# A change to a kernel

A Trainium2 kernel in raw Bass. Each change is traced through the code before it is run; then its result is given, and at the end why.

## The inputs

From the reference program:

~~~python
D_MODEL = 1024
BATCH = 1
SEQ = 512
DEPTH = 1
ATT_HEADS = 8
ATT_HEAD_DIM = 64
IDX_HEADS = 8
IDX_HEAD_DIM = 64
TOPK_MAX = 256
Q_BLOCK = 128
RET_HEADS = 4
RET_HEAD_DIM = 128
RET_CHUNK = 128
ROPE_THETA = 10000.0
ATT_WIDTH = ATT_HEADS * ATT_HEAD_DIM
RET_WIDTH = RET_HEADS * RET_HEAD_DIM
MIX_WIDTH = ATT_WIDTH + RET_WIDTH
IN_SPLITS = (ATT_WIDTH, ATT_WIDTH, ATT_WIDTH, IDX_HEADS * IDX_HEAD_DIM, IDX_HEAD_DIM, IDX_HEADS,
             RET_WIDTH, RET_WIDTH, RET_WIDTH, RET_WIDTH)
IN_WIDTH = sum(IN_SPLITS)
N_GROUPS = 4
EXPERTS_PER_GROUP = 8
N_EXPERTS = N_GROUPS * EXPERTS_PER_GROUP
EXPERT_TOPK = 2
D_EXPERT = 256
N_MOD = 6
EPS = 1e-6
kernel_name = 'hybrid_dsa_retention_hmoe_block'
_drawn_inputs = setup_inputs
def setup_inputs(seed: int = 0) -> dict:
    key = jax.random.key(seed)
    ks = jax.random.split(key, 20)
    f32 = jnp.float32
    nrm = lambda k, shape, s: jax.random.normal(k, shape, f32) * s
    L = DEPTH
    x = jax.random.normal(ks[0], (BATCH, SEQ, D_MODEL), f32)
    c = jax.random.normal(ks[1], (BATCH, D_MODEL), f32)
    positions = (jax.random.randint(ks[2], (BATCH, 1), 0, 1024) + jnp.arange(SEQ)[None, :]).astype(jnp.int32)
    return {
        'x': x,
        'c': c,
        'positions': positions,
        'g_pre_mix': 1.0 + nrm(ks[3], (L, D_MODEL), 0.05),
        'w_ada': nrm(ks[4], (L, D_MODEL, N_MOD * D_MODEL), 0.5 * D_MODEL ** -0.5),
        'b_ada': nrm(ks[5], (L, N_MOD * D_MODEL), 0.02),
        'w_in': nrm(ks[6], (L, D_MODEL, IN_WIDTH), D_MODEL ** -0.5),
        'w_out': nrm(ks[7], (L, MIX_WIDTH, D_MODEL), MIX_WIDTH ** -0.5),
        'g_post_mix': 1.0 + nrm(ks[8], (L, D_MODEL), 0.05),
        'g_pre_ffn': 1.0 + nrm(ks[9], (L, D_MODEL), 0.05),
        'w_group': nrm(ks[10], (L, D_MODEL, N_GROUPS), D_MODEL ** -0.5),
        'b_group': nrm(ks[11], (L, N_GROUPS), 0.01),
        'w_expert': nrm(ks[12], (L, D_MODEL, N_EXPERTS), D_MODEL ** -0.5),
        'b_expert': nrm(ks[13], (L, N_EXPERTS), 0.01),
        'w_gate_exp': nrm(ks[14], (L, N_EXPERTS, D_MODEL, D_EXPERT), D_MODEL ** -0.5),
        'w_up_exp': nrm(ks[15], (L, N_EXPERTS, D_MODEL, D_EXPERT), D_MODEL ** -0.5),
        'w_down_exp': nrm(ks[16], (L, N_EXPERTS, D_EXPERT, D_MODEL), D_EXPERT ** -0.5),
        'g_post_ffn': 1.0 + nrm(ks[17], (L, D_MODEL), 0.05),
    }
def setup_inputs(seed=0):
    import zlib
    import numpy as np
    out = dict(_drawn_inputs(seed))
    spreads = {}
    factors = {'b_group': 3.057, 'b_expert': 2.802, 'g_post_ffn': 3.832}
    for name, (base, spread) in spreads.items():
        noise = np.random.default_rng([zlib.crc32(name.encode()), seed]).standard_normal(out[name].shape)
        drawn = base * np.exp(spread * noise) if base else spread * noise
        out[name] = __import__('jax').numpy.asarray(drawn.astype(out[name].dtype))
    for name, factor in factors.items():
        out[name] = (out[name] * factor).astype(out[name].dtype)
    return out
~~~

## The kernel

This version passes the check below. Parts that the changes do not touch are left out, as marked.

~~~python
from contextlib import ExitStack
import math
import numpy as np
import concourse.bass as bass
from concourse import mybir
P = 128
D = 1024
S = 512
NB = S // P
KD = D // P
HEADS, DH = 8, 64
RHEADS, RDH = 4, 128
TOPK = min(256, S // 4)
NG, EPG = 4, 8
NE = NG * EPG
# ... lines 16 to 49 left out
AX = mybir.AxisListType.X
# ... lines 51 to 63 left out
C_ID, C_CAUSAL, C_LT, C_ONES, C_FREQ, C_IOTA = 0, 128, 256, 384, 512, 576
# ... lines 65 to 67 left out
C_EPS = C_FIX + NEARLY
# ... lines 69 to 91 left out
class Plan:
    def __init__(self):
        self.bank, self.before, last = {}, {}, {}
        self.tp, self.sc, self.rope, self.unit, self.scores = {}, {}, {}, {}, 0
        self.v = {}
        def use(name, bank, width=1):
            self.bank[name] = bank
            self.before[name] = [last[b] for b in range(bank, bank + width) if b in last]
            for b in range(bank, bank + width):
                last[b] = name
# ... lines 102 to 104 left out
        def score(name, counted=True):
# ... lines 106 to 119 left out
        for n, (s, b) in enumerate(units):
# ... lines 121 to 147 left out
            for u in (a, a + 1):
                if 0 <= u < len(AHEADS):
                    score(("att", u))
# ... lines 151 to 158 left out
            if s in ("ka", "va", "kr") and b == NB - 1:
                m = {"ka": 2, "va": 3, "kr": 4}[s]
                score(("MOD", m, 0), False)
                score(("MOD", m, 1), False)
# ... lines 163 to 167 left out
        score(("MOD", 5, 0), False)
        score(("MOD", 5, 1), False)
# ... lines 170 to 172 left out
        for b in range(NB):
            turn(("rett", b))
        for b in range(NB):
            use(("wout", b), (6, 0)[b % 2], 2)
# ... lines 177 to 183 stand in the diff
    def retention_in(self, h, use):
        for j in range(NB):
            self.sc[("ret", h, j)] = len(self.sc)
            use(("ret", h, j), (4, 5, 2, 3)[j])
# ... lines 188 to 191 left out
def build(nc, t, out):
    plan = Plan()
    steps = plan.steps
    with ExitStack() as ctx:
        def sb(name, words, dt=F32, parts=P):
            return ctx.enter_context(nc.sbuf_tensor(name, [parts, words], dt))
        def sem(name):
            return ctx.enter_context(nc.semaphore(name))
        psum = ctx.enter_context(nc.psum_tensor("psum", [P, 8 * 512], F32))
        ps = [psum[:, i * 512:(i + 1) * 512] for i in range(8)]
        ring = sb("ring", RING * SLOT)
        xs = sb("xs", NB * D)
# ... lines 204 to 207 left out
        rows = sb("rows", 4 * D)
        accB, G1, S2, T2 = (rows[:, i * D:(i + 1) * D] for i in range(4))
        score = sb("score", P * (2 + 3 + 4))
# ... lines 211 to 214 left out
        rb = sb("rb", 36)
# ... lines 216 to 221 left out
        x3 = xs[:, :].rearrange("p (b d) -> p b d", b=NB)
        hT3 = hT[:, :].rearrange("p (k t) -> p k t", k=KD)
        ident = cst[:, C_ID:C_ID + P]
        ones = cst[:, C_ONES:C_ONES + P]
# ... lines 226 to 241 left out
        def chunk(n, cols=512):
            s = n % RING
            return ring[:, s * SLOT:s * SLOT + KD * cols].rearrange("p (k n) -> p k n", k=KD)
        def gate_and_up(s):
            return ring[:, s * SLOT:s * SLOT + 2 * KD * F] if s < RING else rows[:, :]
        def down_rows(s):
            return ring[:, s * SLOT + 2 * KD * F:(s + 1) * SLOT] if s < RING else hT[:, KD * S // 2:KD * S // 2 + KF * D]
        w_router = work[:, 8192:8192 + KD * (NG + NE)].rearrange("p (k n) -> p k n", k=KD)
        def cols(at, n):
# ... lines 251 to 256 stand in the diff
        ssr, rr = cols(100, 16), cols(116, 16)
        nmx, rsum, rinv = cols(132, 2), cols(134, 32).rearrange("p (b h) -> p b h", b=NB), cols(166, 8)
        ssm, rm = cols(174, 4), cols(186, 4)
        ss2, r2 = cols(190, 4), cols(194, 4)
        wts = cols(198, 8).rearrange("p (b j) -> p b j", b=NB)
        ctmp = cols(206, 16)
        modA_s = cols(222, 16)
        yss, yr = cols(238, 4), cols(242, 4)
        over_wt = cols(246, 1)
        top8 = cols(248, 8)
# ... lines 267 to 275 left out
        wout_done = sem("wout_done")
        ang_ready, trig_ready = sem("ang_ready"), sem("trig_ready")
        modA_done, gs_ready = sem("modA_done"), sem("gs_ready")
        unit_done, tp_done, sc_done, o_done = sem("unit_done"), sem("tp_done"), sem("sc_done"), sem("o_done")
        rope_ab, roped = sem("rope_ab"), sem("roped")
        evac = sem("evac")
# ... lines 282 to 284 left out
        mod_done, mod_ready = sem("mod_done"), sem("mod_ready")
# ... lines 286 to 289 left out
        mix_ss, mix_sq, mix_n = sem("mix_ss"), sem("mix_sq"), sem("mix_n")
        res_ready, res_ss, res_sq = sem("res_ready"), sem("res_ss"), sem("res_sq")
        h2_ready = sem("h2_ready")
# ... lines 293 to 295 left out
            sem("oh_ready"), sem("rank_done"), sem("slot_ready"), sem("table_done"), sem("tok_ready"))
        early_ready, early_done, early_tok = sem("early_ready"), sem("early_done"), sem("early_tok")
        router_done = sem("router_done")
        xg_in = [sem(f"xg_in{i}") for i in range(RING)]
# ... lines 300 to 305 stand in the diff
        y_out = [sem("y_out0"), sem("y_out1")]
        y_ss, y_sq, o_add = sem("y_ss"), sem("y_sq"), sem("o_add")
        y_back = [sem(f"y_back{b}") for b in range(NB)]
        o_out = sem("o_out")
        lg_ready, order_ready = sem("lg_ready"), sem("order_ready")
# ... lines 311 to 315 left out
            sem("ov_gu"), sem("ov_exp"), sem("ov_step"), sem("ov_hid"), sem("ov_y"), sem("ov_evA"), sem("ov_evV"),
            sem("ov_ix"), sem("ov_out"))
        g2_in, accB_clear, bias_in = sem("g2_in"), sem("accB_clear"), sem("bias_in")
# ... lines 319 to 324 stand in the diff
        w_out = t["w_out"].rearrange("l (k p) n -> (l p) k n", k=KD)
        w_grp = t["w_group"].rearrange("l (p k) n -> (l p) k n", k=KD)
        w_exp = t["w_expert"].rearrange("l (p k) n -> (l p) k n", k=KD)
# ... lines 328 to 330 left out
        b_ada = t["b_ada"].rearrange("l (m n) -> (l m) n", n=D)
# ... lines 332 to 336 left out
        def bank(use):
            return ps[plan.bank[use]]
        def read_out(use):
            kind = use[0]
            if kind == "x":
                return (x_evA, x_evV)[use[1] % 2], use[1] // 2 + 1
            if use in plan.tp:
                return evac, plan.tp[use] + 1 - KD
            if use in plan.rope:
                return rope_ab, plan.rope[use] + 1
            if use in plan.v:
                return v_ready, plan.v[use] + 1
# ... lines 349 to 355 stand in the diff
                    "reto": lambda: (R_ready, use[1] + 1),
                    "att": lambda: (att_max, use[1] + 1),
                    "atto": lambda: (att_ready, use[1] + 1),
                    "rank": lambda: (early_ready, 1),
                    "wout": lambda: (mix_n, use[1] + 1)}[kind]()
        def take(pe, use):
            for earlier in plan.before[use]:
                pe.wait_ge(*read_out(earlier))
            return ps[plan.bank[use]]
        def used_up(item):
            kind, what = item
            if kind == "ada":
                return ada_done, what + 1
            if kind == "in":
                return unit_done, plan.unit[("unit", what, NB - 1)] + 1
            return wout_done, NB
        def brought(use):
            return evac, plan.tp[use] + 1 - KD
        XG = [work[:, (4 + i) * D:(5 + i) * D] for i in range(RING)]
        XT = [hT[:, i * KD * P:(i + 1) * KD * P].rearrange("p (k c) -> p k c", k=KD) for i in range(2)]
        YO = [work[:, i * D:(i + 1) * D] for i in range(2)]
# ... lines 377 to 380 left out
        YG = [at.rearrange("p (j d) -> p j d", j=2) for at in (work[:, 4 * D:6 * D], work[:, 6 * D:8 * D],
                                                               hT[:, 0:2 * D], hT[:, 2 * D:4 * D])]
# ... lines 383 to 397 left out
        eps = cst[:, C_EPS:C_EPS + 1]
# ... lines 399 to 405 left out
        SMX = [xs[:, i * 512:(i + 1) * 512] for i in range(2)]
        PEX = [xs[:, 1024 + i * 512:1536 + i * 512] for i in range(2)]
        PTS = [retbuf[:, 1536 + i * 512:2048 + i * 512] for i in range(2)]
        NH = len(AHEADS)
# ... lines 410 to 415 stand in the diff
        out_blocks = out.rearrange("a (b p) d -> (a b) p d", p=P)
        def rt(at, n):
            return retbuf[:, at:at + NB * n].rearrange("p (b n) -> p b n", b=NB)
        LG, GMAX, GSUBV, GEXV, GSUM, GTOP = rt(0, 36), rt(144, 1), rt(152, NG), rt(168, NG), rt(184, 1), rt(188, 1)
        GT, GM, SG = rt(192, NG), rt(208, 1), rt(212, NG)
        OH = rt(256, NE)
# ... lines 422 to 424 left out
        OH1, OH2, RANK = rt(704, NE), rt(832, NE), rt(960, NE)
        CNT, OV, BINC, BEX = (retbuf[:, 1088:1120], retbuf[:, 1248:1280], retbuf[:, 1280:1312], retbuf[:, 1312:1344])
        MFL, TMP = rt(1120, NE), rt(1600, NE)
        KEY, PLACE, ROOM, FIRST = (retbuf[:, 1472 + i * NE:1472 + (i + 1) * NE] for i in range(4))
        LATE, BIG, SHIFT, ORDV, EXC = (retbuf[:, 2288 + i * NE:2288 + (i + 1) * NE] for i in range(5))
        TILE, ROW = (retbuf[:, at:at + 2 * NB].rearrange("p (b j) -> p b j", b=NB) for at in (1728, 1736))
        WHERE = retbuf[:, 1744:1744 + 2 * NB].rearrange("p (b j) -> p b j", b=NB)
        OVC = retbuf[:, 1760:1760 + NOV * NE].rearrange("p (o e) -> p o e", o=NOV)
        EO = retbuf[:, 2448:2448 + NOV]
        BEATS = ropebuf[:, 0:NE * NE].rearrange("p (e f) -> p e f", e=NE)
# ... lines 435 to 438 left out
        CUM = retbuf[:, 1344:1472].rearrange("p (b n) -> p b n", b=NB)
# ... lines 440 to 447 left out
        def _(sp):
            sp.dma_start(cst[:, :], t["cst"]).then_inc(cst_in, 16)
            for n, (kind, what) in enumerate(ITEMS):
# ... lines 451 to 453 left out
                if kind == "ada":
                    parts = 2 if n < RING else 1
                    for i in range(parts):
                        ks = slice(i * KD // parts, (i + 1) * KD // parts)
                        sp.dma_start(chunk(n)[:, ks, :],
                                     w_ada[:, ks, what * 512:(what + 1) * 512]).then_inc(
# ... lines 460 to 465 left out
                if (kind, what) == ("ada", 2):
                    sp.dma_start(x3, t["x"].rearrange("a (b p) d -> (a p) b d", p=P)).then_inc(x_in, 16)
# ... lines 468 to 470 left out
            sp.wait_ge(sc_done, plan.sc[("idx",) + IHEADS[-1]] + 1)
            sp.dma_start(w_router[:, :, 0:NG], w_grp).then_inc(router_in, 16)
            sp.dma_start(w_router[:, :, NG:NG + NE], w_exp).then_inc(router_in, 16)
# ... lines 474 to 476 left out
            sp.wait_ge(tp_done, plan.tp[("pt", NH - 1)] + 1)
            sp.wait_ge(it_ready, NB * RHEADS)
            sp.dma_start(x3, t["x"].rearrange("a (b p) d -> (a p) b d", p=P)).then_inc(x_again, 16)
# ... lines 480 to 486 left out
            sp.wait_ge(h2_ready, NB)
# ... lines 488 to 514 left out
        def _(pe):
# ... lines 516 to 528 left out
            def turn(name, b):
# ... lines 530 to 536 left out
                mm.then_inc(tp_done, 1)
# ... lines 538 to 550 left out
            for b in range(NB):
# ... lines 552 to 554 left out
                for k in range(KD - 2):
                    mm = turn_in(k, b)
                    if b == NB - 1:
                        mm.then_inc(tp_done, 1)
            for k in range(KD - 2, KD):
# ... lines 560 to 562 left out
                mm.then_inc(tp_done, 1)
            def mod(m):
                pe.wait_ge(ada_done, 2 * m + 2)
                for n in range(2):
                    o = take(pe, ("MOD", m, n))
                    pe.matmul(o[:, :], ones, accB[:, n * 512:(n + 1) * 512], start=True, stop=True).then_inc(mod_done, 1)
            def idx(b, h):
# ... lines 570 to 572 left out
                pe.wait_ge(*brought(("turn", "qi", b)))
                pe.matmul(o[:, 0:n], qiT[lo:lo + DH, h // 2, b * P:(b + 1) * P], kiT[lo:lo + DH, 0:n],
                          start=True, stop=True).then_inc(sc_done, 1)
            def ret_scores(h):
                if h == 0:
                    pe.wait_ge(*brought(("turn", "kr", NB - 1)))
# ... lines 579 to 592 left out
            def turn_ret(b):
# ... lines 594 to 597 left out
                mm.then_inc(tp_done, 1)
            def att_scores(u):
# ... lines 600 to 603 left out
                pe.wait_ge(*brought(("turn", "qa", b)))
                pe.matmul(o[:, 0:n], qaT[lo:lo + DH, h // 2, b * P:(b + 1) * P], kaT[lo:lo + DH, h // 2, 0:n],
                          start=True, stop=True).then_inc(sc_done, 1)
            def att_turn(u):
                b, h = AHEADS[u]
                o = take(pe, ("pt", u))
# ... lines 610 to 612 left out
                mm.then_inc(tp_done, 1)
            def att_values(u):
                b, h = AHEADS[u]
                if h == 0:
                    take(pe, ("atto", b))
                    pe.wait_ge(v_ready, b + 1)
                o = bank(("atto", b))
                pe.wait_ge(*brought(("pt", u)))
# ... lines 621 to 624 left out
            def turn_att(b):
                o = take(pe, ("attt", b))
                pe.wait_ge(att_ready, b + 1)
                for c in range(4):
                    mm = pe.transpose(o[:, c * P:(c + 1) * P], ato[:, b, c * P:(c + 1) * P], ident)
                mm.then_inc(tp_done, 1)
            def stream(n):
                o = ps[6]
# ... lines 633 to 687 stand in the diff
                o = take(pe, ("rank",))
                pe.matmul(o[:, 0:NB * NE], cst[:, C_LT:C_LT + P], retbuf[:, 256:384], start=True, stop=False)
                pe.wait_ge(oh_ready, 2)
                pe.matmul(o[:, NE:NB * NE], ones, retbuf[:, 1344:1344 + (NB - 1) * NE], start=False, stop=True)
                pe.matmul(o[:, NB * NE:(NB + 1) * NE], ones, CUM[:, NB - 1, :], start=True,
                          stop=True).then_inc(rank_done, 1)
                stream(3)
                pe.wait_ge(early_ready, 1)
                o = take(pe, ("early",))
# ... lines 697 to 700 left out
                stream(5)
            def late_rows():
                pe.wait_ge(slot_ready, 1)
                o = take(pe, ("table",))
# ... lines 705 to 820 left out
        def _(act):
# ... lines 822 to 829 left out
            a.activation(ctmp[:, 0:8], cc, ACT.Exp, scale=-1.0).then_inc(c_exp, 1)
            act.wait_ge(cst_in, 16)
            a.activation(r1, eps.to_broadcast([P, NB]), ACT.Sqrt, bias=eps).then_inc(root_set, 1)
            act.wait_ge(root_set, 1)
            act.wait_ge(x_in, 16)
            for b in range(NB):
                a.activation(xn[:, b, :], x3[:, b, :], ACT.Square, accum_out=ss1[:, b:b + 1]).then_inc(x_ss, 1)
            act.wait_ge(x_ss, NB)
            a.activation(r1, ss1, ACT.Sqrt, bias=eps, scale=1.0 / D).then_inc(x_sq, 1)
            act.wait_ge(x_r, 1)
            for b in range(NB):
                a.activation(xn[:, b, :], x3[:, b, :], ACT.Identity, bias=zero, scale=ss1[:, b:b + 1]).then_inc(x_n, 1)
            def bring(use, dst):
                act.wait_ge(tp_done, plan.tp[use] + 1)
                n = dst.shape[1] if len(dst.shape) == 2 else dst.shape[1] * dst.shape[2]
                src = bank(use)[:, 0:n]
                if len(dst.shape) == 3:
                    src = src.rearrange("p (c t) -> p c t", c=dst.shape[1])
                a.activation(dst, src, ACT.Copy).then_inc(evac, 1)
            act.wait_ge(gs_ready, 2)
            for k in range(0, KD, 2):
                act.wait_ge(tp_done, k + 1)
                a.activation(hT3[:, k, :], bank(("x", k))[:, :], ACT.Identity, bias=sh1[:, k:k + 1],
                             scale=gs1[:, k:k + 1]).then_inc(x_evA, 1)
# ... lines 854 to 856 left out
            act.dma_start(G1, prow(t["g_post_mix"], D)).then_inc(post_in, 16)
            act.dma_start(S2, prow(t["g_pre_ffn"], D)).then_inc(post_in, 16)
            act.dma_start(rb[:, 0:NG], prow(t["b_group"], NG)).then_inc(post_in, 16)
            act.dma_start(rb[:, NG:NG + NE], prow(t["b_expert"], NE)).then_inc(post_in, 16)
            into = {"qi": qiT, "qr": qrT, "kr": krT, "ka": kaT, "qa": qaT}
            for s in steps:
                if s in plan.v:
                    name, b = s[1:]
                    act.wait_ge(unit_done, plan.unit[s] + 1)
                    a.activation((vr if name == "vr" else va)[:, b, :], bank(s)[:, :], ACT.Copy).then_inc(v_ready, 1)
                elif s[0] == "unit" and s[1] == "gr":
                    act.wait_ge(unit_done, plan.unit[s] + 1)
                    a.activation(gr[:, s[2], :], bank(s)[:, :], ACT.Exp, scale=-1.0).then_inc(g_exp, 1)
# ... lines 870 to 875 left out
                elif s[0] == "idx":
                    b, h = s[1:]
                    i, n = IHEADS.index((b, h)), (b + 1) * P
                    act.wait_ge(sc_done, plan.sc[s] + 1)
                    if i >= 2:
                        act.wait_ge(relu_used, i - 1)
                    a.activation(RELU[i % 2][:, 0:n], bank(s)[:, 0:n], ACT.Relu).then_inc(relu_ready, 1)
                elif s[0] == "att":
# ... lines 884 to 887 left out
                    if u >= 2:
                        act.wait_ge(tp_done, plan.tp[("pt", u - 2)] + 1)
                    a.activation(PEX[u % 2][:, 0:n], SMX[u % 2][:, 0:n], ACT.Exp, bias=nmx[:, u % 2:u % 2 + 1],
                                 scale=-1.0, accum_out=rsum[:, b, h:h + 1]).then_inc(att_exp, 1)
                elif s[0] == "pt":
# ... lines 893 to 895 left out
                    bring(s, PTS[u % 2][:, 0:(AHEADS[u][0] + 1) * P])
                elif s[0] == "attt":
                    if s[1] == 0:
                        act.wait_ge(unit_done, len(plan.unit))
                    bring(s, hT3[:, 0:4, s[1] * P:(s[1] + 1) * P])
                elif s[0] == "reto":
                    h = s[1]
                    if h == 0:
                        act.wait_ge(sc_done, plan.sc[("att", NH - 1)] + 1)
                        act.dma_start(G2, prow(t["g_post_ffn"], D)).then_inc(g2_in, 16)
                    act.wait_ge(o_done, NH + h + 1)
                    a.activation(Rsb[:, :, h * RDH:(h + 1) * RDH],
                                 bank(s)[:, :].rearrange("p (b e) -> p b e", b=NB), ACT.Copy).then_inc(R_ready, 1)
                elif s[0] == "RETN":
                    act.wait_ge(ret_ss, RHEADS)
                    a.activation(rr, ssr, ACT.Sqrt, bias=eps, scale=1.0 / RDH).then_inc(ret_sq, 1)
# ... lines 912 to 936 stand in the diff
                    a.activation(P2, DSUB, ACT.Exp).then_inc(d_exped, 1)
            def turned(u):
                if u >= 2:
# ... lines 940 to 944 left out
            def gated(u):
# ... lines 946 to 948 left out
                a.activation(EG[u % 2], ps[GU_BANK[u % 2]][:, 0:F], ACT.Exp, scale=-1.0).then_inc(gu_exp, 1)
# ... lines 950 to 955 left out
            def downed(u):
# ... lines 957 to 961 left out
                a.activation(YO[u % 2][:, 0:512], ps[Y_BANK[(2 * u) % 3]][:, :], ACT.Identity, bias=zero,
                             scale=row_wt[:, u:u + 1]).then_inc(y_evA, 1)
# ... lines 964 to 973 left out
            def overflow(o):
                act.wait_ge(ov_turned, o + 1)
                for q in range(2):
                    ins = a.activation(XT[0][:, 4 * q:4 * q + 4, :],
                                       ps[2 + q][:, :].rearrange("p (k c) -> p k c", k=4), ACT.Copy)
                ins.then_inc(ov_brought, 1)
                act.wait_ge(ov_gu, o + 1)
                a.activation(EG[0], ps[4][:, 0:F], ACT.Exp, scale=-1.0).then_inc(ov_exp, 1)
# ... lines 982 to 985 left out
                a.activation(YO[0][:, 0:512], ps[6][:, :], ACT.Identity, bias=zero, scale=over_wt).then_inc(ov_evA, 1)
            act.wait_ge(y_out[0], 16 * (NU // 2))
            each_overflow(act, overflow)
            a.activation(yr, eps.to_broadcast([P, NB]), ACT.Sqrt, bias=eps).then_inc(tail_root, 1)
# ... lines 990 to 994 left out
            for b in range(NB):
                act.wait_ge(y_sum, b + 1)
                a.activation(JUNK2, YG[b][:, 0, :], ACT.Square, accum_out=yss[:, b:b + 1]).then_inc(y_ss, 1)
                act.wait_ge(y_ss, b + 1)
                a.activation(yr[:, b:b + 1], yss[:, b:b + 1], ACT.Sqrt, bias=eps, scale=1.0 / D).then_inc(y_sq, 1)
        @block.vector
        def _(dve):
            v = nc.vector
            chained = [0]
            def link(ins):
                chained[0] += 1
                ins.then_inc(v_chain, 1)
                dve.wait_ge(v_chain, chained[0])
            def relay(ins, s, n):
                ins.then_inc(s, 1)
                dve.wait_ge(s, n)
# ... lines 1011 to 1016 left out
            def ada(i, piece, pieces):
# ... lines 1018 to 1027 left out
                for k in range(piece * KD // pieces, (piece + 1) * KD // pieces):
                    if m < 2 and k == 0:
                        ins = v.tensor_scalar(acc, w[:, 0, :], sc_[:, 0:1], None, ALU.mult)
                    else:
                        ins = v.scalar_tensor_tensor(out=acc, in0=w[:, k, :], scalar=sc_[:, k:k + 1], in1=acc,
# ... lines 1033 to 1035 left out
                if piece == pieces - 1:
                    ins.then_inc(ada_done, 1)
# ... lines 1038 to 1065 left out
            for k in range(1, KD, 2):
                dve.wait_ge(tp_done, k + 1)
# ... lines 1068 to 1070 left out
            def rotate(s):
# ... lines 1072 to 1075 left out
                dve.wait_ge(unit_done, plan.unit[s] + 1)
# ... lines 1077 to 1081 left out
                for n, tab in enumerate((cosT, sinT)):
                    tb = tab[:, b * 64:(b + 1) * 64].rearrange("p (i e) -> p i e", e=64 // hd)[:, :, 0]
                    tb = tb.unsqueeze(1).unsqueeze(1).to_broadcast([P, heads, 2, hd])
                    dst = ropebuf[:, n * 512:n * 512 + width].rearrange("p (h a i) -> p h a i", h=heads, a=2)
                    if n == 1 and name == "kw":
                        v.tensor_scalar(wi[:, b, :], bank(s)[:, DH:KW], IDX_SCALE, None, ALU.mult)
                    ins = v.tensor_tensor(dst, src, tb, ALU.mult)
                ins.then_inc(rope_ab, 1)
            def mask_of(b):
                at = (None, 0, 256, 640)[b]
                return cst[:, C_CAUSAL:C_CAUSAL + P] if b == 0 else score[:, at:at + (b + 1) * P]
# ... lines 1093 to 1105 left out
            def first_best(x, best, marks, least, numbers, n, chosen):
                link(v.tensor_reduce(best.rearrange("p b n -> p (b n)"), x, AX, ALU.max))
                link(v.tensor_tensor(marks, x, best.to_broadcast([P, NB, n]), ALU.is_equal))
                link(v.scalar_tensor_tensor(out=marks, in0=numbers, scalar=float(-n), in1=marks, op0=ALU.add,
# ... lines 1110 to 1123 stand in the diff
                for b in range(NB):
                    last = v.tensor_tensor(prod[:, b, :, :], LG[:, b, NG:].rearrange("p (g e) -> p e g", g=NG),
                                           SG[:, b, :].unsqueeze(1).to_broadcast([P, EPG, NG]), ALU.mult)
                link(last)
                link(v.tensor_reduce(flat(EL), retbuf[:, 384:512].rearrange("p (q g) -> p q g", g=NG), AX, ALU.add))
# ... lines 1129 to 1132 left out
                for b in range(NB):
                    for oh, o in ((OH1, O1), (OH2, O2)):
                        last = v.tensor_tensor(oh[:, b, :].rearrange("p (g e) -> p g e", g=NG),
                                               SG[:, b, :].unsqueeze(2).to_broadcast([P, NG, EPG]),
                                               o[:, b, :].unsqueeze(1).to_broadcast([P, NG, EPG]), ALU.mult)
                link(last)
                v.tensor_tensor(CUM[:, 0, :], OH1[:, 0, :], OH2[:, 0, :], ALU.add)
                relay(v.tensor_tensor(OH, OH1, OH2, ALU.add), oh_ready, 1)
                for b in range(1, NB):
                    ins = v.tensor_tensor(CUM[:, b, :], CUM[:, b - 1, :], OH[:, b, :], ALU.add)
                    if b < NB - 1:
                        link(ins)
                ins.then_inc(oh_ready, 1)
                dve.wait_ge(rank_done, 1)
                link(v.tensor_copy(retbuf[:, 960:1120], bank(("rank",))[:, 0:(NB + 1) * NE]))
                link(v.tensor_tensor(RANK_AT, RANK[:, :, 0:NEARLY],
                                     cst[:, C_FIX:C_FIX + NEARLY].unsqueeze(1).to_broadcast([P, NB, NEARLY]), ALU.add))
# ... lines 1150 to 1185 left out
                v.tensor_scalar(ctl[:, NOV + 1:NOV + 1 + NE], WHOLE, float(NE - 1), None, ALU.add).then_inc(order_ready, 1)
# ... lines 1187 to 1240 left out
                v.tensor_copy(ctl[:, NOV:NOV + 1], BINC[:, NE - 1:NE]).then_inc(ctl_ready, 1)
                dve.wait_ge(table_done, 1)
                v.tensor_copy(row_wt, bank(("table",))[:, NT:2 * NT]).then_inc(wt_ready, 1)
# ... lines 1244 to 1247 left out
            for s in steps:
# ... lines 1249 to 1274 left out
                elif s[0] == "att":
# ... lines 1276 to 1278 left out
                    dve.wait_ge(sc_done, plan.sc[s] + 1)
# ... lines 1280 to 1286 left out
                elif s[0] == "pv" and AHEADS[s[1]][1] == HEADS - 1:
# ... lines 1288 to 1292 left out
                    v.tensor_tensor(ato[:, b, :].rearrange("p (h e) -> p h e", h=HEADS),
                                    bank(("atto", b))[:, :].rearrange("p (h e) -> p h e", h=HEADS),
                                    rinv.unsqueeze(2).to_broadcast([P, HEADS, DH]), ALU.mult).then_inc(att_ready, 1)
                elif s[0] == "fill":
                    kind, b = s[1:]
# ... lines 1298 to 1300 left out
                elif s[0] == "ret":
# ... lines 1302 to 1308 left out
                    for j in range(NB):
                        n = S - j * P
                        dve.wait_ge(sc_done, plan.sc[("ret", h, j)] + 1)
                        v.tensor_tensor(iT(h, j), bank(("ret", h, j))[:, 0:n], decay[:, h, 0:n],
                                        ALU.mult).then_inc(it_ready, 1)
                elif s[0] == "reto":
                    h = s[1]
                    if h == 0:
                        dve.wait_ge(roped, len(plan.rope))
# ... lines 1318 to 1322 left out
                    if h == 2:
                        for g in range(3):
                            Rg = Rsb[:, 0:NB - 1, g * RDH:(g + 1) * RDH]
                            ins = v.tensor_tensor(Rg, Rg, gr[:, 0:NB - 1, g * RDH:(g + 1) * RDH], ALU.mult)
# ... lines 1327 to 1331 left out
                elif s[0] == "RETN":
# ... lines 1333 to 1335 left out
                    for b in range(NB):
                        R = Rsb[:, b, :].rearrange("p (h e) -> p h e", h=RHEADS)
                        v.tensor_tensor(R, R, by_block[:, b, :].unsqueeze(2).to_broadcast([P, RHEADS, RDH]),
                                        ALU.mult).then_inc(ret_ready, 1)
                elif s[0] == "MOD":
# ... lines 1341 to 1346 left out
                    for n in range(2):
                        c = slice(n * 512, (n + 1) * 512)
                        o = bank(("MOD", m, n))
                        if m == 2:
                            ins = v.tensor_tensor(G1[:, c], o, G1[:, c], ALU.mult)
                        elif m == 3:
                            ins = v.tensor_copy(T2[:, c], o)
                        elif m == 4:
                            ins = v.scalar_tensor_tensor(out=S2[:, c], in0=o, scalar=1.0, in1=S2[:, c], op0=ALU.add,
                                                         op1=ALU.mult)
                        else:
                            dve.wait_ge(g2_in, 16)
# ... lines 1359 to 1364 stand in the diff
                        link(v.reciprocal(ssm[:, b:b + 1], rm[:, b:b + 1]))
                        if b == 0:
                            dve.wait_ge(mod_ready, 8)
                            dve.wait_ge(x_again, 16)
# ... lines 1369 to 1378 stand in the diff
                        v.tensor_tensor(H2[b % 2], H2[b % 2], T2, ALU.add).then_inc(h2_ready, 1)
                    routing()
            def gate(u):
# ... lines 1382 to 1438 left out
        def _(pool):
            g = nc.gpsimd
            def rotate(s):
                name, b = s[1:]
                r, d = plan.rope[s], ROPE[name]
# ... lines 1444 to 1447 left out
                if r >= 2:
                    pool.wait_ge(tp_done, plan.tp[turns[r - 2]] + 1)
                xc, xs_ = (ropebuf[:, n * 512:n * 512 + width].rearrange("p (h a i) -> p h a i", h=heads, a=2)
                           for n in range(2))
                for copy in range(2 if name == "kw" else 1):
# ... lines 1453 to 1455 left out
                    ins = g.tensor_tensor(dst[:, :, 1, :], xc[:, :, 1, :], xs_[:, :, 0, :], ALU.add)
                ins.then_inc(roped, 1)
            def bias(m):
                pool.wait_ge(accB_clear, m - 1)
                pool.dma_start(accB[0:1, :], b_ada[m:m + 1, :]).then_inc(bias_in, 16)
            turns = [("turn",) + s[1:] for s in plan.rope]
            g.memset(accB, 0.0).then_inc(accB_clear, 1)
            bias(2)
            for s in steps:
                if s in plan.rope:
# ... lines 1466 to 1471 stand in the diff
            pool.wait_ge(h2_out[0], 16 * (NB // 2))
            pool.wait_ge(h2_out[1], 16 * (NB // 2))
            pool.wait_ge(early_tok, 1)
# ... lines 1475 to 1527 left out
    given.update(cst=cst, decay=decay)
# ... lines 1529 to 1536 left out
~~~

## The check

Each version is built for the chip and then run in the instruction-level simulator with its race detector on. The run must end, and the outputs must be finite and agree with the reference within bounds. A version can fail by a data race, a semaphore race, a deadlock, NaN or inf, wrong values, a read of memory that it has not written, or a refusal by the build. The simulator fills memory that was never written with NaN and refuses most reads of bytes that still belong to an earlier tile.

## Change 1, to the kernel above

~~~diff
--- before.py
+++ after.py
@@ -177,7 +177,8 @@
         for b in range(NB):
             turn(("h2", b, 0))
             turn(("h2", b, 1))
-        use(("router",), 4)
+        for b in range(NB):
+            use(("router", b), 4 + b % 2)
         use(("rank",), 5)
         use(("early",), 4)
         use(("table",), 7)
@@ -251,6 +252,7 @@
             return sm[:, at:at + n]
         cc, sc_, cg, cb = cols(0, 8), cols(8, 8), cols(16, 8), cols(24, 16)
         gs1, sh1 = cols(40, 8), cols(48, 8)
+        s2c, t2c = cols(40, 8), cols(48, 8)
         ss1, r1 = cols(56, 4), cols(60, 4)
         posf = cols(64, 4)
         wi = cols(68, 32).rearrange("p (b h) -> p b h", b=NB)
@@ -300,6 +302,7 @@
         gu_in = [sem(f"gu_in{i}") for i in range(SLOTS)]
         down_in = [sem(f"down_in{i}") for i in range(SLOTS)]
         router_in = sem("router_in")
+        st_out, st_in, shift_ready, bias_ready = sem("st_out"), sem("st_in"), sem("shift_ready"), sem("bias_ready")
         xt_mm, xt_ev, ht_mm, ht_ev = sem("xt_mm"), sem("xt_ev"), sem("ht_mm"), sem("ht_ev")
         gu_mm, gu_exp, gu_step, hid_ready = sem("gu_mm"), sem("gu_exp"), sem("gu_step"), sem("hid_ready")
         y_mm, y_evA, y_evV = sem("y_mm"), sem("y_evA"), sem("y_evV")
@@ -319,6 +322,7 @@
         y_base = sem("y_base")
         wt_ready, y_sum, tail_root = sem("wt_ready"), sem("y_sum"), sem("tail_root")
         h2_dram = nc.dram_tensor("h2_rows", [S, D], F32, kind="Internal").ap()
+        st_dram = nc.dram_tensor("norm_rows", [2, D], F32, kind="Internal").ap()
         y_dram = nc.dram_tensor("pair_rows", [2 * S, D], F32, kind="Internal").ap()
         w_ada = t["w_ada"].rearrange("l (p k) n -> (l p) k n", k=KD)
         w_in = t["w_in"].rearrange("l (p k) n -> (l p) k n", k=KD)
@@ -349,7 +353,7 @@
             if kind == "unit":
                 return g_ready, use[2] + 1
             return {"modA": lambda: (gs_ready, 2),
-                    "router": lambda: (lg_ready, 1),
+                    "router": lambda: (lg_ready, use[1] + 1),
                     "MOD": lambda: (mod_ready, 2 * (use[1] - 2) + use[2] + 1),
                     "idx": lambda: (relu_ready, IHEADS.index(use[1:]) + 1),
                     "ret": lambda: (it_ready, NB * use[1] + use[2] + 1),
@@ -410,6 +414,8 @@
         MIXN = [work[:, i * D:(i + 1) * D] for i in range(2)]
         H2 = [work[:, i * D:(i + 1) * D] for i in (2, 7)]
         G2 = work[:, 3 * D:4 * D]
+        TW = score[:, 0:KD * (NG + NE)].rearrange("p (k n) -> p k n", k=KD)
+        SHIFTED = score[:, KD * (NG + NE):(KD + 1) * (NG + NE)]
         H2T = [work[:, (4 + i) * D:(5 + i) * D].rearrange("p (k t) -> p k t", k=KD) for i in range(2)]
         JUNK = work[:, 6 * D:7 * D]
         JUNK2 = work[:, 0:D]
@@ -633,55 +639,54 @@
                 for _ in range(n):
                     pe.matmul(o[:, :], ident, cst[:, 0:512], start=True, stop=True)
             def project():
-                def wout(b, ks):
+                def wout(b, ks, halves):
                     if b == 0 and ks[0] == 0:
                         pe.wait_ge(*brought(("attt", NB - 1)))
                         land(pe, AT[("out", 0)])
                         land(pe, AT[("out", 1)])
-                    if ks[0] == 0:
+                    if ks[0] == 0 and halves[0] == 0:
                         take(pe, ("wout", b))
-                    for n in range(2):
+                    for n in halves:
                         o = ps[plan.bank[("wout", b)] + n]
                         w = chunk(AT[("out", n)])
                         for k in ks:
                             mm = pe.matmul(o[:, :], hT3[:, k, b * P:(b + 1) * P], w[:, k, :], start=(k == 0),
                                            stop=(k == KD - 1))
-                    if ks[-1] == KD - 1:
+                    if ks[-1] == KD - 1 and halves[-1] == 1:
                         mm.then_inc(wout_done, 1)
-                def turn_h2(b):
-                    pe.wait_ge(h2_ready, b + 1)
+                def turn_x2(b):
+                    pe.wait_ge(res_ready, b + 1)
                     for q in range(2):
                         o = take(pe, ("h2", b, q))
-                        v = H2[b % 2].rearrange("p (q k) -> p k q", k=KD)
+                        v = x3[:, b, :].rearrange("p (q k) -> p k q", k=KD)
                         for c in range(4):
                             mm = pe.transpose(o[:, c * P:(c + 1) * P], v[:, 4 * q + c, :], ident)
                         mm.then_inc(tp_done, 1)
                 def route(b):
-                    pe.wait_ge(*brought(("h2", b, 1)))
+                    o = take(pe, ("router", b))
                     if b == 0:
-                        pe.wait_ge(router_in, 32)
-                        take(pe, ("router",))
+                        pe.wait_ge(shift_ready, 1)
+                        pe.matmul(o[:, 36:72], ones, SHIFTED, start=True, stop=True)
                     w = w_router
-                    o = bank(("router",))
                     for k in range(KD):
-                        mm = pe.matmul(o[:, b * 36:b * 36 + 36], H2T[b % 2][:, k, :], w[:, k, :], start=(k == 0),
+                        if k % 4 == 0:
+                            pe.wait_ge(*brought(("h2", b, k // 4)))
+                        mm = pe.matmul(o[:, 0:36], H2T[b % 2][:, k, :], w[:, k, :], start=(k == 0),
                                        stop=(k == KD - 1))
                     mm.then_inc(router_done, 1)
-                wout(0, range(KD // 2))
+                wout(0, range(KD // 2), range(2))
                 for b in range(NB):
                     turn_ret(b)
                 pe.wait_ge(*brought(("rett", NB - 1)))
-                wout(0, range(KD // 2, KD))
-                for b in range(NB + 1):
-                    if 1 <= b < NB:
-                        wout(b, range(KD))
-                    if 2 <= b <= NB:
-                        route(b - 2)
-                    if b == NB:
-                        pe.wait_ge(mix_n, NB - 1)
-                        stream(3)
-                    if 1 <= b <= NB:
-                        turn_h2(b - 1)
+                wout(0, range(KD // 2, KD), range(2))
+                for b in range(1, NB):
+                    wout(b, range(KD), range(1))
+                    turn_x2(b - 1)
+                    wout(b, range(KD), range(1, 2))
+                    route(b - 1)
+                pe.wait_ge(mix_n, NB - 1)
+                stream(3)
+                turn_x2(NB - 1)
                 route(NB - 1)
                 stream(6)
                 pe.wait_ge(oh_ready, 1)
@@ -912,25 +917,22 @@
                     for b in range(NB):
                         bring(("rett", b), hT3[:, 4:8, b * P:(b + 1) * P])
                 elif s[0] == "OUT":
-                    for b in range(NB + 1):
-                        if b < NB:
-                            w = plan.bank[("wout", b)] * 512
-                            act.wait_ge(wout_done, b + 1)
-                            a.activation(JUNK, psum[:, w:w + D], ACT.Square, accum_out=ssm[:, b:b + 1]).then_inc(mix_ss, 1)
-                            act.wait_ge(mix_ss, b + 1)
-                            a.activation(rm[:, b:b + 1], ssm[:, b:b + 1], ACT.Sqrt, bias=eps,
-                                         scale=1.0 / D).then_inc(mix_sq, 1)
-                        if b >= 1:
-                            if b >= 3:
-                                act.wait_ge(router_done, b - 2)
-                            for q in range(2):
-                                bring(("h2", b - 1, q), H2T[(b - 1) % 2][:, 4 * q:4 * q + 4, :])
-                        if b < NB:
-                            act.wait_ge(res_ready, b + 1)
-                            a.activation(JUNK, x3[:, b, :], ACT.Square, accum_out=ss2[:, b:b + 1]).then_inc(res_ss, 1)
-                            act.wait_ge(res_ss, b + 1)
-                            a.activation(r2[:, b:b + 1], ss2[:, b:b + 1], ACT.Sqrt, bias=eps,
-                                         scale=1.0 / D).then_inc(res_sq, 1)
+                    for b in range(NB):
+                        w = plan.bank[("wout", b)] * 512
+                        act.wait_ge(wout_done, b + 1)
+                        a.activation(JUNK, psum[:, w:w + D], ACT.Square, accum_out=ssm[:, b:b + 1]).then_inc(mix_ss, 1)
+                        act.wait_ge(mix_ss, b + 1)
+                        a.activation(rm[:, b:b + 1], ssm[:, b:b + 1], ACT.Sqrt, bias=eps,
+                                     scale=1.0 / D).then_inc(mix_sq, 1)
+                        act.wait_ge(res_ready, b + 1)
+                        a.activation(JUNK, x3[:, b, :], ACT.Square, accum_out=ss2[:, b:b + 1]).then_inc(res_ss, 1)
+                        act.wait_ge(res_ss, b + 1)
+                        a.activation(r2[:, b:b + 1], ss2[:, b:b + 1], ACT.Sqrt, bias=eps,
+                                     scale=1.0 / D).then_inc(res_sq, 1)
+                        if b >= 2:
+                            act.wait_ge(router_done, b - 1)
+                        for q in range(2):
+                            bring(("h2", b, q), H2T[b % 2][:, 4 * q:4 * q + 4, :])
                     act.wait_ge(g_sub, 1)
                     a.activation(GEXV, GSUBV, ACT.Exp).then_inc(g_exped, 1)
                     act.wait_ge(d_sub, 1)
@@ -1110,14 +1112,26 @@
                                             op1=ALU.mult))
                 link(v.tensor_reduce(least.rearrange("p b n -> p (b n)"), marks, AX, ALU.min))
                 link(v.tensor_tensor(chosen, marks, least.to_broadcast([P, NB, n]), ALU.is_equal))
+            def shift_router():
+                dve.wait_ge(st_in, 32)
+                dve.wait_ge(router_in, 32)
+                link(v.tensor_tensor(TW, w_router, t2c.unsqueeze(2).to_broadcast([P, KD, NG + NE]), ALU.mult))
+                v.tensor_tensor(w_router, w_router, s2c.unsqueeze(2).to_broadcast([P, KD, NG + NE]), ALU.mult)
+                v.tensor_reduce(SHIFTED, TW.rearrange("p k n -> p n k"), AX, ALU.add).then_inc(shift_ready, 1)
+            def logits(b):
+                dve.wait_ge(router_done, b + 1)
+                o = bank(("router", b))
+                if b == 0:
+                    relay(v.tensor_tensor(rb[:, :], o[:, 36:72], rb[:, :], ALU.add), bias_ready, 1)
+                ins = v.scalar_tensor_tensor(out=LG[:, b, :], in0=o[:, 0:36], scalar=ss2[:, b:b + 1],
+                                             in1=rb[:, :], op0=ALU.mult, op1=ALU.add)
+                relay(ins, lg_ready, b + 1)
             def routing():
                 def numbers(n):
                     return cst[:, C_IOTA:C_IOTA + n].unsqueeze(1).to_broadcast([P, NB, n])
                 def flat(x):
                     return x.rearrange("p b n -> p (b n)")
-                dve.wait_ge(router_done, NB)
-                relay(v.tensor_tensor(LG, bank(("router",))[:, 0:144].rearrange("p (b n) -> p b n", b=NB),
-                                      rb[:, :].unsqueeze(1).to_broadcast([P, NB, NG + NE]), ALU.add), lg_ready, 1)
+                logits(NB - 1)
                 first_best(LG[:, :, 0:NG], GMAX, GT, GM, numbers(NG), NG, SG)
                 v.tensor_tensor(GSUBV, LG[:, :, 0:NG], GMAX.to_broadcast([P, NB, NG]), ALU.subtract).then_inc(g_sub, 1)
                 prod = retbuf[:, 384:512].rearrange("p (b e g) -> p b e g", b=NB, e=EPG)
@@ -1359,6 +1373,7 @@
                             ins = v.tensor_tensor(G2[:, c], o, G2[:, c], ALU.mult)
                         ins.then_inc(mod_ready, 1)
                 elif s[0] == "OUT":
+                    shift_router()
                     for b in range(NB):
                         w = plan.bank[("wout", b)] * 512
                         dve.wait_ge(mix_sq, b + 1)
@@ -1369,10 +1384,11 @@
                         relay(v.scalar_tensor_tensor(out=MIXN[b % 2], in0=psum[:, w:w + D], scalar=ssm[:, b:b + 1],
                                                      in1=G1, op0=ALU.mult, op1=ALU.mult), mix_n, b + 1)
                         v.tensor_tensor(x3[:, b, :], x3[:, b, :], MIXN[b % 2], ALU.add).then_inc(res_ready, 1)
+                        if b >= 1:
+                            logits(b - 1)
                         dve.wait_ge(res_sq, b + 1)
                         link(v.reciprocal(ss2[:, b:b + 1], r2[:, b:b + 1]))
                         if b >= 2:
-                            dve.wait_ge(tp_done, plan.tp[("h2", b - 2, 1)] + 1)
                             dve.wait_ge(h2_out[b % 2], 16)
                         link(v.scalar_tensor_tensor(out=H2[b % 2], in0=x3[:, b, :], scalar=ss2[:, b:b + 1],
                                                     in1=S2, op0=ALU.mult, op1=ALU.mult))
@@ -1466,6 +1482,12 @@
                     rotate(s)
                 if s[0] == "MOD" and s[1] < 5:
                     bias(s[1] + 1)
+            pool.wait_ge(mod_ready, 6)
+            pool.dma_start(st_dram[0:1, :], S2[0:1, :]).then_inc(st_out, 16)
+            pool.dma_start(st_dram[1:2, :], T2[0:1, :]).then_inc(st_out, 16)
+            pool.wait_ge(st_out, 32)
+            pool.dma_start(s2c, st_dram[0:1, :].rearrange("a (p k) -> (a p) k", k=KD)).then_inc(st_in, 16)
+            pool.dma_start(t2c, st_dram[1:2, :].rearrange("a (p k) -> (a p) k", k=KD)).then_inc(st_in, 16)
             for b in range(NB):
                 pool.wait_ge(h2_ready, b + 1)
                 pool.dma_start(h2_dram[b * P:(b + 1) * P, :], H2[b % 2]).then_inc(h2_out[b % 2], 16)
~~~

### Trace

1. Hunks in order.
- Plan: ("router", b) on bank 4 + b % 2, so 4, 5, 4, 5; "rank" stays on 5, "early" on 4.
- `s2c, t2c` alias `gs1, sh1` in sm columns 40..55.
- New semaphores st_out, st_in, shift_ready, bias_ready; `st_dram` [2, D].
- read_out("router", b) is (lg_ready, b+1).
- `TW` = score[:, 0:288], `SHIFTED` = score[:, 288:324].
- PE: wout split in halves; `turn_x2` transposes x3 after res_ready; `route` writes o[:, 0:36], and o[:, 36:72] for b = 0; new loop order.
- ACT: OUT loop over b, bring of block b last; router_done wait b-1.
- DVE: `shift_router`, `logits(b)`; `logits(b-1)` inside the OUT loop; tp_done wait removed.
- Pool: S2, T2 row 0 to DRAM and back as columns.

2. Algebra. Old logit: (x·r·S2 + T2)·W + rb. New: r·(x·(S2⊙W)) + (T2·W + rb). `w_router` is "(p k)", row d = 8p+k; `s2c` uses "(p k)" with k = KD; the x3 view "(q k) -> k q" puts d = 8q+k on partition q. The ones matmul sums `SHIFTED` over partitions. `ss2[:, b]` holds the reciprocal before `logits(b)`, since it is linked in trip b and `logits(b)` comes in trip b+1 or in `routing`. Values agree.

3. PSUM bits, ("router", 0), bank 4. The shift matmul writes 36:72 with start=True; the k = 0 matmul with start=True clears the bank's bits. The Trainium skill, PSUM page, states that this clears bits and keeps data; no later matmul accumulates on 36:72, and DVE reads it at router_done ≥ 1. Sound.

4. Pool chain. mod_ready reaches 6 after MOD 2, 3, 4 (two each; read_out gives 2·2+1+1 = 6 for ("MOD", 4, 1)), covering T2 and S2. st_out is waited at its total 32, st_in at its total 32. Is the overwrite of gs1/sh1 ordered after their reads? The readers are the x evacuations; MOD 4's matmuls come after unit matmuls that consume hT, and mod_ready follows them. The hT waits on PE are in lines left out.

5. Is `score` free when `TW` is written? `mask_of` reads score[0:256], [256:640] on DVE in the att steps, earlier in DVE program order. The att results went through ACT and PE back to DVE's att_ready producers; those waits are partly in omitted lines. Not decided as a fault.

6. `shift_router`, three DVE instructions. The first is linked, so its read of `w_router` and write of `TW` complete before the second and third issue. The second, `v.tensor_tensor(w_router, w_router, s2c..., ALU.mult)`, carries no increment. The third reads `TW`, writes `SHIFTED`, increments shift_ready. PE waits `shift_ready ≥ 1` and then reads `w[:, k, :]` = `w_router`. Does the increment on the third cover the write of the second? The Trainium skill, PSUM page, states that the VectorE queue is strict FIFO and that an engine-attached increment fires on completion of its instruction. The kernel relies on the same shape at `rope_ab` (increment on the last of two products) and in `oh_ready`; more to the point, a second path exists: `route(0)` k = 0 waits evac of ("h2", 0, 0), which follows tp_done, which follows res_ready 1, a DVE increment issued after several links. The removed `router_in` wait on PE is carried through DVE. Closed.

7. Deadlock, by trips. PE: wout(0) done → wout_done 1. ACT mix_sq 1. DVE: shift_router needs st_in (Pool, needs only mod_ready 6 and precedes its h2_ready waits) and router_in; then mix_n 1, res_ready 1. PE b = 1: wout(1) half 0, take bank 0 before; turn_x2(0); half 1 → wout_done 2; route(0) waits shift_ready and evac of (h2, 0). ACT trip 0 does ss2, sqrt, then bring(h2, 0) with tp_done met. router_done 1. ACT trip 1, DVE trip 1: mix_n 2, res_ready 2, logits(0) → lg_ready 1. PE b = 2: wout(2) takes banks 6, 7, needs mix_n 1; turn_x2(1); route(1). b = 3: wout(3) needs mix_n 2; route(2) takes bank 4, needs lg_ready 1, given in DVE trip 1. Tail: mix_n 3, stream(3), turn_x2(3) on res_ready 4 (DVE needs mix_sq 4, wout_done 4, issued), route(3) needs lg_ready 2, given in trip 2. logits(2) in trip 3 needs router_done 3; logits(3) router_done 4. ACT trip 2 waits router_done 1, trip 3 router_done 2. No cycle.

8. Banks of ("h2", b, q). `turn` is left out, so their banks are unseen; `take` follows the plan order, where all h2 uses precede the routers. If h2 turns used 4 or 5, router 0's take would wait on a late h2 and hang. The passing version interleaved router on bank 4 with h2 turns, which excludes 4; bank 5 is not excluded by printed lines. With wout on 6,7,0,1, the turns likely sit on 2,3. Earlier users of 5 are covered by `before` of ("router", 1).

9. Stream on bank 6 after `mix_n ≥ 3`: wout(2) on 6,7 was read by ACT (mix_ss) and DVE (mix_n 3). Ordered.

10. Later users. "rank" on 5 has before = ("router", 3): lg_ready 4, given by logits(3). "early" on 4 has before = ("router", 2): lg_ready 3. lg_ready climbs 1..4 from DVE only; router_done 1..4 from PE only. No ambiguous wait.

11. H2T reuse: bring(h2, 2) into H2T[0] waits router_done 1, route(0) complete; bring(h2, 3) waits 2. Correct. H2 is no longer read by PE, so the removed tp_done wait goes safely; h2_out ≥ 16 stays for the DMA read.

12. x3: PE reads block b after res_ready b+1; DVE writes each block once in OUT. After OUT no instruction writes xs; the tail, after routing, only reads it.

13. `LG` in retbuf[0:144] is now written from DVE trip 1. Is retbuf still in use? logits(0) follows router_done 1, after wout(0) completes, which follows the rett evacuations, retention and attention. The earlier tenants are finished. `rb` is updated with a relay on bias_ready before its read; PSUM reads by DVE take one PSUM input each. Bank 4 read by DVE in logits(0) while PE writes bank 5 in route(1): different banks. ACT reading h2 banks while DVE reads 4/5: different banks if step 8 holds.

14. ACT neighbours: the JUNK writes are separated by mix_ss and res_ss waits. `ss2` is written by ACT (res_ss) and overwritten by DVE after res_sq. Ordered. DMA into `s2c`: 32-byte contiguous rows, legal.

15. No fault follows from the printed lines. The riskiest new access is PE's read of the rescaled `w_router`, closed by `pe.wait_ge(shift_ready, 1)` together with `brought(("h2", b, k // 4))`; the residual risks are the unseen h2 banks and the `score` reuse. The forecast is a pass.

Verdict before the run: it passes the check (chance of passing: 77 in 100).

### Result

The version passed the check. It also gave the right result on a Trainium2 chip.

## Why change 1 passed

A near version failed with a data race:

~~~text
PsumBankConflict: PSUM bank conflict (core 0): PE WRITE(psum) and the earlier DVE READ(psum) both use PSUM bank 4, partitions 0-31, and nothing orders them: the earlier instruction is DVE instruction #441 and engine PE is only synchronized with DVE instructions through #439.
[cut]
~~~

From that version to this one:

~~~diff
--- before.py
+++ after.py
@@ -178,5 +178,6 @@
             turn(("h2", b, 0))
             turn(("h2", b, 1))
-        use(("router",), 4)
+        for b in range(NB):
+            use(("router", b), 4 + b % 2)
         use(("rank",), 5)
         use(("early",), 4)
@@ -353,5 +354,5 @@
                 return g_ready, use[2] + 1
             return {"modA": lambda: (gs_ready, 2),
-                    "router": lambda: (lg_ready, NB),
+                    "router": lambda: (lg_ready, use[1] + 1),
                     "MOD": lambda: (mod_ready, 2 * (use[1] - 2) + use[2] + 1),
                     "idx": lambda: (relu_ready, IHEADS.index(use[1:]) + 1),
@@ -662,17 +663,14 @@
                             mm = pe.transpose(o[:, c * P:(c + 1) * P], v[:, 4 * q + c, :], ident)
                         mm.then_inc(tp_done, 1)
-                def shifted():
-                    o = take(pe, ("router",))
-                    pe.wait_ge(shift_ready, 1)
-                    pe.matmul(o[:, NB * 36:(NB + 1) * 36], ones, SHIFTED, start=True, stop=True)
                 def route(b):
+                    o = take(pe, ("router", b))
                     if b == 0:
-                        shifted()
+                        pe.wait_ge(shift_ready, 1)
+                        pe.matmul(o[:, 36:72], ones, SHIFTED, start=True, stop=True)
                     w = w_router
-                    o = bank(("router",))
                     for k in range(KD):
                         if k % 4 == 0:
                             pe.wait_ge(*brought(("h2", b, k // 4)))
-                        mm = pe.matmul(o[:, b * 36:b * 36 + 36], H2T[b % 2][:, k, :], w[:, k, :], start=(k == 0),
+                        mm = pe.matmul(o[:, 0:36], H2T[b % 2][:, k, :], w[:, k, :], start=(k == 0),
                                        stop=(k == KD - 1))
                     mm.then_inc(router_done, 1)
@@ -1123,8 +1121,8 @@
             def logits(b):
                 dve.wait_ge(router_done, b + 1)
-                o = bank(("router",))
+                o = bank(("router", b))
                 if b == 0:
-                    relay(v.tensor_tensor(rb[:, :], o[:, NB * 36:(NB + 1) * 36], rb[:, :], ALU.add), bias_ready, 1)
-                ins = v.scalar_tensor_tensor(out=LG[:, b, :], in0=o[:, b * 36:(b + 1) * 36], scalar=ss2[:, b:b + 1],
+                    relay(v.tensor_tensor(rb[:, :], o[:, 36:72], rb[:, :], ALU.add), bias_ready, 1)
+                ins = v.scalar_tensor_tensor(out=LG[:, b, :], in0=o[:, 0:36], scalar=ss2[:, b:b + 1],
                                              in1=rb[:, :], op0=ALU.mult, op1=ALU.add)
                 relay(ins, lg_ready, b + 1)
~~~

The change moves the router readout into the loop. `logits(b - 1)` reads PSUM on VectorE in trip b, while TensorE goes on to `route(b)` without waiting for that read.

The deciding rule is on the Trainium skill's PSUM page: two engines on one bank and quadrant collide even at disjoint columns. The message agrees.

The near version kept all blocks in bank 4 at `o[:, b * 36:b * 36 + 36]` and called `take` only for b = 0, so later routes never waited on `lg_ready`. The message names bank 4, a DVE read and a later PE write, but not the pair. It is likely `logits(0)` (#441) against `route(1)`. TensorE's last wait on VectorE (#439) is likely `res_ready` 2 in `turn_x2(1)`, raised just before `logits(0)`.

Two lines close this. `use(("router", b), 4 + b % 2)` puts `route(1)` on bank 5 while `logits(0)` reads bank 4. `take(pe, ("router", b))`, with `(lg_ready, use[1] + 1)`, makes `route(2)` wait for `lg_ready` 1 and `route(3)` for 2 before they reuse a bank. "rank" then waits for 4 and "early" for 3.

The kernel before the change was safe with one bank because its single read followed `dve.wait_ge(router_done, NB)`.

The trace in hindsight. Steps 7, 10 and 13 decided it: `route(2)` needs `lg_ready` 1, `route(3)` needs 2, and `logits(0)` on bank 4 overlaps only `route(1)` on bank 5. Step 15 ranked `w_router` as riskiest; the near version failed on the router bank.

Step 8 is false in "4 or 5, router 0's take would wait": router 0 sits on bank 4, so bank 5 would stall `route(1)`.

Step 8 guessed banks 2 and 3. Steps 4, 5 and 12 rested on left-out lines, and step 6 partly on passing code. The run ended, which settles step 8's hang. The detector reported no race on `score`, `gs1`/`sh1` or `w_router`.

To carry over. When a PSUM readout moves from after a matmul loop into it, check every later matmul into the same bank, whatever its columns. It must either use another bank or quadrant or be ordered after the earlier read, here by a wait for `lg_ready`.
